# A change to a kernel

A Trainium2 kernel in raw Bass. Each change is traced through the code before it is run; then its result is given, and at the end why.

## The inputs

From the reference program:

~~~python
D_MODEL = 1024
BATCH = 1
SEQ = 256
DEPTH = 2
DEC_BATCH = 1
DEC_SEQ = 32
PAST_LEN = 512
CHUNK = 64
N_A = DEPTH // 2
N_B = DEPTH - N_A
HEAD_DIM = 64
N_HEADS = D_MODEL // HEAD_DIM
DECAY_LORA = 64
AAA_LORA = 64
GATE_LORA = 128
N_GROUPS = 4
EXP_PER_GROUP = 4
N_EXPERTS = N_GROUPS * EXP_PER_GROUP
EXP_HIDDEN = 256
TOP_K_INNER = 2
Q_BLOCK = 128
FORGET_BIAS = 2.0
ALPHA = (2.0 * DEPTH) ** 0.25
BETA = (8.0 * DEPTH) ** -0.25
LN_EPS = 1e-5
GN_EPS = 64e-5
F32 = jnp.float32
kernel_name = 'yoco_rwkv7_fox_hmoe_step'
~~~

The reference program's inputs, by name, type and shape:

~~~text
x_prompt: float32 [1, 256, 1024]
x_sample: float32 [1, 32, 1024]
state_shift: float32 [1, 1, 1024]
state_wkv: float32 [1, 1, 16, 64, 64]
cache_k: float32 [1, 512, 16, 64]
cache_v: float32 [1, 512, 16, 64]
cache_logf: float32 [1, 512, 16]
c_prompt: float32 [1, 1024]
c_sample: float32 [1, 1024]
ada_w: float32 [2, 1024, 6144]
ada_b: float32 [2, 6144]
ln_g: float32 [2, 2, 1024]
ln_b: float32 [2, 2, 1024]
a_mu: float32 [1, 6, 1024]
a_w_rkv: float32 [1, 3, 1024, 1024]
a_w0: float32 [1, 1024]
a_w1: float32 [1, 1024, 64]
a_w2: float32 [1, 64, 1024]
a_a0: float32 [1, 1024]
a_a1: float32 [1, 1024, 64]
a_a2: float32 [1, 64, 1024]
a_g1: float32 [1, 1024, 128]
a_g2: float32 [1, 128, 1024]
a_k_k: float32 [1, 1024]
a_k_a: float32 [1, 1024]
a_r_k: float32 [1, 16, 64]
a_lnx_g: float32 [1, 1024]
a_lnx_b: float32 [1, 1024]
a_w_o: float32 [1, 1024, 1024]
kv_w: float32 [1024, 2048]
f_w: float32 [1024, 16]
f_b: float32 [16]
b_wq: float32 [1, 1024, 1024]
b_wo: float32 [1, 1024, 1024]
rg_w: float32 [2, 1024, 4]
rg_b: float32 [2, 4]
re_w: float32 [2, 1024, 16]
re_b: float32 [2, 16]
exp_wg: float32 [2, 16, 1024, 256]
exp_wu: float32 [2, 16, 1024, 256]
exp_wd: float32 [2, 16, 256, 1024]
~~~

## The kernel

This version passes the check below. Parts that the changes do not touch are left out, as marked.

~~~python
from contextlib import ExitStack
import concourse.bass as bass
import numpy as np
from concourse import mybir
F32 = mybir.dt.float32
I32 = mybir.dt.int32
ALU = mybir.AluOpType
ACT = mybir.ActivationFunctionType
AX = mybir.AxisListType.X
P = 128
D, KT = 1024, 8
TP, TS = 256, 32
T = TP + TS
NTT = 3
TOK = (128, 128, 32)
# ... lines 16 to 18 left out
NG, EPG, NE = 4, 4, 16
FH = 256
C = 64
TROWS = 384
JMAX = 8
# ... lines 24 to 29 stand in the diff
ACOL = KT * T
GC = 2 * T
NGRP = 4
WCOL = KT * 512
ECOL = KT * 512 + 2 * D
NSLOT = 4
ADA_SLOTS = 24
ADA_TURN = 4
ADA_TURNS = ADA_SLOTS // ADA_TURN
# ... lines 39 to 41 left out
VEC = {n: i * KT for i, n in enumerate(
# ... lines 43 to 57 left out
class Chain:
    def __init__(self, eng, sem):
        self.eng, self.sem, self.base, self.k, self.turn, self.per = eng, sem, 0, 0, None, 0
    def did(self, ins):
        self.k += 1
        return ins.then_inc(self.sem, 1)
    def settle(self):
        at = self.base + self.k
        self.eng.wait_ge(self.sem, at if self.turn is None else self.turn * self.per + at)
    def link(self, ins):
        self.did(ins)
        self.settle()
    def until(self, mark):
        self.eng.wait_ge(self.sem, self.base + mark)
    def enter(self, turn, per):
        self.base, self.k, self.turn, self.per = self.base + self.k, 0, turn, per
# ... lines 74 to 106 left out
        self.at = {}
# ... lines 108 to 124 left out
    before, last = {}, {}
    for job, b0 in BANK.items():
        banks = range(b0, b0 + (2 if job[:-1] == "KR" else 1))
        before[job] = sorted({last[b] for b in banks if b in last})
# ... lines 129 to 163 left out
    before, last = {}, {}
    for job, b0 in ABANK.items():
        banks = range(b0, b0 + (2 if job[:-1] in ("S", "SS", "ST") else 1))
        before[job] = sorted({last[b] for b in banks if b in last})
# ... lines 168 to 171 left out
def build(nc, I, O):
    ctx = ExitStack()
    with ctx:
# ... lines 175 to 184 left out
        ring = sb("ring", [P, 2 * WCOL])
# ... lines 186 to 188 left out
        TBL = sb("TBL", [P, NE * 4], I32)
        IDXJ = [sb(f"IDXJ{b}", [P, 4], I32) for b in range(2)]
        JI = [sb(f"JI{i}", [1, 28], I32) for i in range(2)]
# ... lines 192 to 198 left out
        arena = sb("arena", [P, ARENA])
        ps = ctx.enter_context(nc.psum_tensor("ps", [P, 8, 512], F32))
# ... lines 201 to 204 left out
        def cut(a, n):
            assert a + n <= ARENA, (a, n, ARENA)
            return arena[:, a:a + n]
        def act_flat(i):
            return cut(i * ACOL, ACOL)
        def acts(i):
            return act_flat(i).rearrange("p (k t) -> p k t", k=KT)
# ... lines 212 to 214 left out
        def co(name, rows=P, cols=P):
            return con[0:rows, CONST[name]:CONST[name] + cols]
        ident, ones = co("ident"), co("ones")
# ... lines 218 to 233 left out
        zsum_, ssum, lnm2 = (lnw[:, i * T:(i + 1) * T] for i in range(3))
        lnmu, lnr = zsum_, ssum
# ... lines 236 to 242 left out
        at = [10 * ACOL]
        def take(n):
            at[0] += n
            return cut(at[0] - n, n)
# ... lines 247 to 268 left out
        stP = [pairs(take(512)) for _ in range(2)]
        assert at[0] <= ARENA - 512
        def wkv_tokens(i):
            return (TP, TS) if i == 0 else ((i - 1) * C, C)
# ... lines 273 to 276 left out
        at = [7 * ACOL]
        vt = take(2 * D).rearrange("p (j d) -> p j d", j=2)
        vtS = take(D)
        Pp = [[take(384) for _ in range(2)] for _ in range(2)]
        PT = [[take(384) for _ in range(2)] for _ in range(2)]
        Ps, PsT, PsT5 = ([take(n) for _ in range(2)] for n in (NKEY, 512, 128))
        CK, CV = ([take(1024) for _ in range(2)] for _ in range(2))
        sm = take(32)
        nF = take(T)
        nFS = take(NKEY)
# ... lines 287 to 300 stand in the diff
        at = [5 * ACOL]
        RT = take(16 * NTT * 16).rearrange("p (a b) -> p a b", a=16)
        JT = take(8 * JMAX * 16).rearrange("p (a b) -> p a b", a=8)
        LG = take(NTT * 20).rearrange("p (i n) -> p i n", i=NTT)
        lgf = take(T)[0:20]
        assert at[0] <= 6 * ACOL
        at = [2 * ACOL]
        xselT = [take(512) for _ in range(2)]
# ... lines 309 to 314 stand in the diff
                return cut((6 * ACOL, 6 * ACOL + WCOL, 3 * ACOL, 11 * ACOL)[j], WCOL)
            if turn == 3:
                return er[0][:, 0:WCOL] if j == ADA_TURN - 1 else cut(ARENA - 512 - NSLOT * ECOL + j * WCOL, WCOL)
# ... lines 318 to 324 stand in the diff
            lora2_done lora2_act kk_sq norm_mm norm_root bc_mm kk_ready ka_ready decay_ready pre_ready prod_ready norm_inv bonus_mm bonus_done
# ... lines 326 to 332 stand in the diff
            o_ydve o_scat o_over z_in0 z_in1 zsum zt_mm zt_free
            fw_in attn_small f_mm f_act f_neg f_scan nf_ready kv_out logf_out g_in0 g_in1 att_mm att_dve att_act
            out_done o_free passed dve_ch act_ch pool_ch""".split()
# ... lines 336 to 339 left out
        def constant(eng):
            eng.sem_inc(s["passed"], 1)
        def further(eng, layer):
            n = eng.value_load(JI[layer][0:1, 24:25], min_val=0, max_val=JMAX // 2)
            before = eng.value_load(JI[0][0:1, 24:25], min_val=0, max_val=JMAX // 2) if layer else 0
            return n, before
        @block.sync
        def _(sp):
            sp.dma_start(vec[:], I["vecs"]).then_inc(s["consts_in"], 16)
            sp.dma_start(con[:], I["consts"]).then_inc(s["consts_in"], 16)
            sp.dma_start(small[:], I["small"]).then_inc(s["consts_in"], 16)
            sp.dma_start(act_flat(A_X), I["x"]).then_inc(s["x_in"], 16)
            def weights(slot, j):
                sp.dma_start(wslot[j].rearrange("p k n -> p (k n)"),
                             I["w"][bass.ds(slot, 1)].rearrange("a p n -> p (a n)")).then_inc(wready[j], 16)
# ... lines 355 to 357 left out
            def ada_weights(turn, j):
                sp.dma_start(ada_buf(turn, j), I["w"][turn * ADA_TURN + j]).then_inc(s[f"ada_in{j}"], 16)
# ... lines 360 to 363 left out
            sp.dma_start(lw, I["lora"]).then_inc(s["lora_in"], 16)
# ... lines 365 to 367 left out
            for turn in (1, 2):
                for j in range(ADA_TURN):
                    if turn > 1 or j:
                        sp.wait_ge(s["ada_done"], turn * ADA_TURN + j)
                    ada_weights(turn, j)
            sp.wait_ge(s["ada_done"], 3 * ADA_TURN)
# ... lines 374 to 381 left out
            def gate_up_dma(e, layer):
                sp.dma_start(er[e % NSLOT][:, 0:WCOL], I["experts"][e + layer * NE][:, 0:WCOL])\
                    .then_inc(s[f"e_in{e % NSLOT}"], 16)
            def down_dma(e, layer):
                sp.dma_start(er[e % NSLOT][:, WCOL:ECOL], I["experts"][e + layer * NE][:, WCOL:ECOL])\
                    .then_inc(s[f"e_dn{e % NSLOT}"], 16)
            def moe_loads(layer):
                sp.dma_start(rw[:], I["rw"][layer]).then_inc(s["rw_in"], 16)
# ... lines 390 to 400 left out
                for e in range(NSLOT, NE):
                    sp.wait_ge(s["gu_mm"], layer * NE + e - NSLOT + 1)
                    gate_up_dma(e, layer)
                    sp.wait_ge(s["dn_mm"], layer * NE + e - NSLOT + 1)
# ... lines 405 to 407 left out
                with sp.If(np_ > 0):
                    with sp.Fori(0, np_) as j:
                        sp.wait_ge(s["o_dn"], (before + j) * 2 + AHEAD)
                        for b in range(2):
                            sp.wait_ge(s["dn_mm"], (layer + 1) * NE - NSLOT + 1 + b)
# ... lines 413 to 426 stand in the diff
            for piece in range(4 * ADA_TURN, ADA_SLOTS):
                if piece > 4 * ADA_TURN:
                    sp.wait_ge(s["ada_done"], piece)
                ada_weights(piece // ADA_TURN, piece % ADA_TURN)
            half(7, 0)
            sp.wait_ge(s["ada_done"], ADA_SLOTS)
            moe_loads(1)
            sp.wait_ge(s["x_ready"], 4 * KT)
# ... lines 435 to 442 left out
        def _(pe):
            mm = nc.tensor.matmul
# ... lines 445 to 463 left out
            def ada_slot(turn, j):
                pe.wait_ge(s[f"ada_in{j}"], 16 * (turn + 1))
                if turn in (2, 4, 5) and j == 0:
                    pe.wait_ge(s["mod_ready"], turn * ADA_TURN)
                if turn == 4 and j == 0:
                    pe.wait_ge(s["f_neg"], 1)
                buf = ada_buf(turn, j)
                w = buf.rearrange("p (k q n) -> p k q n", k=2, q=4)
                for k in range(2):
                    for q in range(4):
                        last = mm(ps[32 * q:32 * q + 32, ADA_BANK[turn], :], c2[:, 2 * j + k, :], w[:, k, q, :],
                                  start=j == 0 and k == 0, stop=j == ADA_TURN - 1 and k == 1)
                last.then_inc(s["ada_done"], 1)
            def ada_columns(turn):
                pe.wait_ge(s["ada_rows"], turn + 1)
                if turn:
                    pe.wait_ge(s["mod_ready"], turn * ADA_TURN)
# ... lines 481 to 526 left out
            project(0, mixed(0), ready=lambda k: pe.wait_ge(s["mix_ready"], k + 1))
# ... lines 528 to 658 left out
            for k in range(KT):
# ... lines 660 to 662 left out
                mm(ps[:, k % 4, 0:T], co("bones"), acts(A_A)[:, k, :], start=True, stop=True)\
                    .then_inc(s["bonus_mm"], 1)
            pe.wait_ge(s["bonus_done"], KT)
            for k in range(KT):
                if k >= 4:
                    pe.wait_ge(s["gn_cent"], k - 3)
                mm(ps[:, k % 4, 0:T], co("bmean"), acts(A_Y)[:, k, :], start=True, stop=True)\
# ... lines 670 to 672 left out
            for k in range(KT):
                if k >= 4:
                    pe.wait_ge(s["gn_rstd"], k - 3)
                mm(ps[:, k % 4, 0:T], co("bmean"), acts(A_A)[:, k, :], start=True, stop=True)\
# ... lines 677 to 692 stand in the diff
                for k in range(KT):
                    pe.wait_ge(s["h_ready"], H0 + 2 * KT * layer + k + 1)
                    pe.wait_ge(s["hs_ready"], KT * layer + k + 1)
                    last = mm(ps[0:20, 0, 0:T], r[:, k, :], Hh[:, k, :], start=k == 0, stop=k == KT - 1)
                last.then_inc(s["lg_mm"], 1)
                pe.wait_ge(s["lg_act"], layer + 1)
                for i, n in enumerate(TOK):
                    last = tr(ps[0:n, 1, i * 20:(i + 1) * 20], lgf[:, i * P:i * P + n], 20)
                last.then_inc(s["lg_t"], 1)
                for i, n in enumerate(TOK):
# ... lines 703 to 708 left out
                mask = RT[:, 8, :].rearrange("p (i e) -> p i e", i=3)
                for i, n in enumerate(TOK):
                    o = ps[:, 0, i * 16:(i + 1) * 16]
                    for i2 in range(i):
                        mm(o, ones, mask[:, i2, :], start=i2 == 0, stop=False)
# ... lines 714 to 733 stand in the diff
                    return last
                def gate_up(slot, b):
                    for k in range(KT):
                        o = k % 4 * P + k // 4 * C
                        for j in range(2):
                            last = mm(ps[64 * j:64 * j + 64, 2 + b, 0:256], xselT[b][:, o:o + C],
# ... lines 740 to 743 left out
                def down(slot, b):
                    for f in range(2):
                        for n in range(2):
                            last = mm(ps[64 * n:64 * n + 64, 4 + b, :], hidT[b][:, f * C:(f + 1) * C],
# ... lines 748 to 750 left out
                def step_t(e):
                    pe.wait_ge(s[f"gath{e % NSLOT}"], 16 * (layer * NE // NSLOT + e // NSLOT + 1))
                    rows_in(xsel[e % NSLOT], e % 2).then_inc(s["xt_mm"], 1)
                def step_u(e):
                    pe.wait_ge(s[f"e_in{e % NSLOT}"], 16 * (layer * NE // NSLOT + e // NSLOT + 1))
                    pe.wait_ge(s["xt_act"], n0 + e + 1)
                    gate_up(e % NSLOT, e % 2).then_inc(s["gu_mm"], 1)
# ... lines 758 to 760 left out
                def step_d(e):
                    pe.wait_ge(s["ht2_ready"], n0 + e + 1)
                    pe.wait_ge(s[f"e_dn{e % NSLOT}"], 16 * (layer * NE // NSLOT + e // NSLOT + 1))
                    if n0 + e >= 2:
                        pe.wait_ge(s["y_dve"], n0 + e - 1 + AHEAD)
                    down(e % NSLOT, e % 2).then_inc(s["dn_mm"], 1)
                step_t(0)
                for e in range(NE):
# ... lines 769 to 774 stand in the diff
                step_d(NE - 1)
                pe.wait_ge(s["jobs_ready"], layer + 1)
                np_, base = further(pe, layer)
                with pe.If(np_ > 0):
                    with pe.Fori(0, np_) as j:
# ... lines 780 to 790 left out
                        pe.wait_ge(s["y_dve"], (layer + 1) * NE + AHEAD)
                        pe.wait_ge(s["o_ydve"], n * 2 + AHEAD)
                        for b in range(2):
# ... lines 794 to 802 stand in the diff
                        pe.wait_ge(s["zsum"], 2 * layer + k // 4 + 1)
                    if c >= 4:
                        pe.wait_ge(s["zt_free"], c - 3)
# ... lines 806 to 818 stand in the diff
            fwv = fw.rearrange("p (k n) -> p k n", k=KT)
            for k in range(KT):
                last = mm(ps[0:80, 7, 0:T], fwv[:, k, :], X[:, k, :], start=k == 0, stop=k == KT - 1)
# ... lines 822 to 824 left out
            Q, Kf, Vf = acts(A_Q), acts(A_KO), acts(A_VO)
            n16 = (slice(0, 16), slice(64, 80))
            def attend(job):
# ... lines 828 to 831 left out
                if name[:3] == "ada":
                    ada_slot(t, int(name[3]))
# ... lines 834 to 935 left out
        def _(dve):
            V = nc.vector
            ch = Chain(dve, s["dve_ch"])
            did, settle, link = ch.did, ch.settle, ch.link
# ... lines 940 to 972 left out
            dve.wait_ge(s["mod_ready"], ADA_TURN)
# ... lines 974 to 976 left out
            dve.sem_inc(s["mod_go"], 1)
# ... lines 978 to 1007 left out
            dve.sem_inc(s["decay_ready"], 1)
# ... lines 1009 to 1021 left out
            for k in range(KT):
# ... lines 1023 to 1025 left out
                dve.sem_inc(s["kk_ready"], 1)
                did(V.tensor_tensor(B[:, k, :], KK[:, k, :], A[:, k, :], ALU.mult))
            settle()
            dve.sem_inc(s["pre_ready"], 1)
            def chunk_mask(name):
                return bc(con[:, CHUNK[name]:CHUNK[name] + 64], 1, [P, KT, 64])
            def wkv(job):
                name, i = job[:-1], int(job[-1])
                if name == "mod":
                    parts(i)
                    if i == 2:
                        dve.wait_ge(s["mod_ready"], 3 * ADA_TURN)
# ... lines 1038 to 1055 left out
                elif name in ("D", "E16", "E32"):
                    made("L")
                    out, mask = {"D": ("Da", "d16"), "E16": ("E16", "e16"), "E32": ("E32", "e32")}[name]
# ... lines 1059 to 1080 left out
                elif name in ("KQ", "RK"):
# ... lines 1082 to 1084 left out
                    a, mask = {"KQ": (0, "up64"), "RK": (1, "upi64")}[name]
# ... lines 1086 to 1111 left out
            dve.sem_inc(s["prod_ready"], 1)
            for k in range(KT):
# ... lines 1114 to 1116 left out
                dve.sem_inc(s["bonus_done"], 1)
                did(V.tensor_scalar(K[:, k, :], K[:, k, :], v("lnx_b", k), None, ALU.add))
            for k in range(KT):
                dve.wait_ge(s["gn_mean"], k + 1)
                did(V.tensor_tensor(Y[:, k, :], Y[:, k, :], ps[:, k % 4, 0:T], ALU.subtract))
                settle()
                dve.sem_inc(s["gn_cent"], 1)
            mark = {}
            for i in range(KT + 2):
                for step, k in enumerate((i, i - 1, i - 2)):
# ... lines 1127 to 1131 left out
                    elif step == 1:
                        ch.until(mark[0, k])
                        did(V.scalar_tensor_tensor(Y[:, k, :], Y[:, k, :], v("lnx_g", k), K[:, k, :],
                                                   ALU.mult, ALU.add))
                    else:
                        ch.until(mark[1, k])
# ... lines 1138 to 1156 stand in the diff
                                                   Z[:, k, a:b], ALU.mult, ALU.add))
                    settle()
                    dve.sem_inc(freed, 1)
# ... lines 1160 to 1165 stand in the diff
                dve.wait_ge(s["ln_mu"], n + 1)
                dve.wait_ge(s["ln_sq"], KT * (n + 1))
                for k in range(2):
                    center(k)
                dve.wait_ge(s["ln_m2"], n + 1)
                dve.wait_ge(s["ln_var"], n + 1)
                link(V.scalar_tensor_tensor(lnr, ps[:, 5, 0:T], LN_EPS, lnm2, ALU.add, ALU.subtract))
# ... lines 1173 to 1190 stand in the diff
                did(V.tensor_copy(L3[0:TS, 2, :], ps[0:TS, 1, 40:60]))
                settle()
                gl = L3[:, :, 0:NG]
                def row(i, n):
                    return RT[:, i, 0:NTT * n].rearrange("p (i n) -> p i n", i=NTT)
                def col(i, j):
                    return RT[:, i, NTT * j:NTT * (j + 1)]
                def b3(x, n):
                    return bc(x, 2, [P, NTT, n])
                def first_max(vals, n, mx, eq, out, cn, vm):
                    link(V.tensor_reduce(mx, vals, AX, ALU.max))
                    link(V.tensor_tensor(eq, vals, b3(mx, n), ALU.is_equal))
                    link(V.tensor_tensor(eq, eq, bc(cn, 1, [P, NTT, n]), ALU.mult))
# ... lines 1204 to 1208 left out
                mask, posE, pr = row(8, NE), row(9, NE), row(10, NE)
                first_max(gl, NG, gmax, eq4, gsel, c4, vm)
                link(V.tensor_tensor(ex, gl, b3(gmax, NG), ALU.subtract))
                dve.sem_inc(s["rt_exp_in"], 1)
# ... lines 1213 to 1222 left out
                dve.sem_inc(s["rt_exp_in"], 1)
                link(V.tensor_tensor(mask, oh1, oh2, ALU.add))
                dve.sem_inc(s["mask_ready"], 1)
# ... lines 1226 to 1232 left out
                val = VAL[:].rearrange("p (i e c) -> p i e c", i=NTT, e=NE)
# ... lines 1234 to 1240 left out
                link(V.scalar_tensor_tensor(place, ps[:, 0, 0:48].rearrange("p (i e) -> p i e", i=NTT), 1.0, mask,
                                            ALU.add, ALU.mult))
                def select(g):
                    if 4 * layer + g >= 2:
                        dve.wait_ge(s["sel_mm"], 4 * layer + g - 1)
                    n4 = [P, NTT, 4, C]
                    V.tensor_tensor(SEL[g % 2].rearrange("p (i e j) -> p i e j", i=NTT, e=4),
# ... lines 1248 to 1270 stand in the diff
                    dve.wait_ge(s["tbl_scat"], 96)
                for r, (oh, w) in enumerate(((oh1, w1), (oh2, w2_))):
                    link(V.tensor_tensor(pr, oh, posE, ALU.mult))
                    link(V.tensor_reduce(dm, pr, AX, ALU.add))
# ... lines 1275 to 1277 left out
                    settle()
                dve.sem_inc(s["ent_ready"], 1)
                cnt = JT[0:1, 7, 0:16]
                J = [JT[0:1, i, 0:16] for i in range(3)]
                link(V.tensor_scalar(J[0], cnt, float(C), None, ALU.is_gt))
                for n in range(2, 5):
                    link(V.scalar_tensor_tensor(J[0], cnt, float(n * C), J[0], ALU.is_gt, ALU.add))
                link(V.tensor_tensor_scan(J[1], ones[0:1, 0:16], J[0], 0.0, ALU.mult, ALU.add))
                link(V.tensor_tensor(J[2], J[1], J[0], ALU.subtract))
# ... lines 1287 to 1306 left out
                dve.sem_inc(s["jobs_ready"], 1)
# ... lines 1308 to 1320 left out
                def step_d(e):
                    dve.wait_ge(s["dn_mm"], n0 + e + 1)
                    if n0 + e >= NSLOT:
                        dve.wait_ge(s[f"z_scat{e % NSLOT}"], 16 * ((n0 + e) // NSLOT))
                    weighted(e % 2, ysel[e % NSLOT], TBL[:, 4 * e + 2:4 * e + 3]).then_inc(s["y_dve"], 1)
                for e in range(NE):
                    step_u(e)
# ... lines 1328 to 1333 stand in the diff
                    with dve.Fori(0, np_) as j:
                        n = base + j
                        for b in range(2):
                            dve.wait_ge(s["o_silu"], n * 2 + b + 1)
# ... lines 1338 to 1346 left out
                for h in range(2):
                    c = slice(h * 512, (h + 1) * 512)
                    dve.wait_ge(s[f"z_in{h}"], 48 * (layer + 1))
# ... lines 1350 to 1352 left out
                    dve.sem_inc(s["zsum"], 1)
# ... lines 1354 to 1359 left out
            dve.wait_ge(s["mod_ready"], 4 * ADA_TURN)
            one_more((1, 1))
            dve.sem_inc(s["mod_go"], 1)
            dve.wait_ge(s["f_mm"], 1)
            link(V.tensor_scalar(lft[0][0:80, :], ps[0:80, 7, 0:T], small[0:80, 0:1], None, ALU.add))
            dve.sem_inc(s["f_neg"], 1)
            dve.wait_ge(s["f_act"], 1)
            link(V.scalar_tensor_tensor(lfo[0:80, :], lft[0][0:80, :], 0.0, lft[1][0:80, :], ALU.min, ALU.subtract))
            dve.sem_inc(s["f_scan"], 1)
# ... lines 1369 to 1380 left out
            dve.sem_inc(s["nf_ready"], 1)
# ... lines 1382 to 1438 left out
        def _(act):
            Ac = nc.scalar.activation
            ch = Chain(act, s["act_ch"])
            did, settle, link = ch.did, ch.settle, ch.link
            act.wait_ge(s["consts_in"], 48)
            Ac(csig[:], vec[:, VEC_C:VEC_C + 2 * KT], ACT.Sigmoid).then_inc(s["csig_done"], 1)
            def rows_of(turn):
                if turn:
                    act.wait_ge(s["ada_t"], turn + AHEAD)
                act.wait_ge(s["ada_done"], (turn + 1) * ADA_TURN)
# ... lines 1449 to 1543 left out
            def layer_norm(n):
                Z, layer = acts(ZB[n]), n // 2
                for k in range(KT):
                    act.wait_ge(s["z_ready"], KT * n + k + 1)
                    Ac(acts(SQB[n])[:, k, :], Z[:, k, :], ACT.Square).then_inc(s["ln_sq"], 1)
                act.wait_ge(s["ln_mean"], n + 1)
                Ac(lnmu, ps[:, 4, 0:T], ACT.Copy).then_inc(s["ln_mu"], 1)
                act.wait_ge(s["ln_mu"], n + 1)
                Ac(lnm2, lnmu, ACT.Square).then_inc(s["ln_m2"], 1)
                act.wait_ge(s["ln_inv"], n + 1)
                Ac(lnr, lnr, ACT.Sqrt).then_inc(s["ln_rstd"], 1)
                for k in range(KT):
                    act.wait_ge(s["u_ready"], KT * n + k + 1)
                    if n % 2:
                        Ac(X[:, k, :], Z[:, k, :], ACT.Identity, scale=v(f"g{layer}1", k), bias=v(f"b{layer}1", k))\
                            .then_inc(s["x_ready"], 1)
# ... lines 1560 to 1562 left out
            def moe(layer):
# ... lines 1564 to 1578 left out
                Ac(RT[:, 15, 21:24], RT[:, 15, 18:21], ACT.Exp).then_inc(s["rt_exp_out"], 1)
# ... lines 1580 to 1608 left out
                for i in range(NSLOT):
                    act.wait_ge(s[f"z_scat{i}"], 16 * (n0 + NE) // NSLOT)
                zr = zbuf[layer].rearrange("(r t h) d -> t r h d", r=2, h=2)
                for h in range(2):
                    for i, n in enumerate(TOK):
                        act.dma_start(zin[0:n, i, :, h * 512:(h + 1) * 512], zr[i * P:i * P + n, :, h, :])\
                            .then_inc(s[f"z_in{h}"], 16)
# ... lines 1616 to 1625 left out
            act.wait_ge(s["x_ready"], 2 * KT)
# ... lines 1627 to 1632 left out
            Ac(lft[1][0:80, :], lft[1][0:80, :], ACT.Ln, bias=ones[0:80, 0:1]).then_inc(s["f_act"], 1)
# ... lines 1634 to 1699 left out
        def _(pool):
            Pl = nc.gpsimd
            for n in ONE_AHEAD:
                pool.sem_inc(s[n], AHEAD)
            Pl.dma_start(ENT[:], I["ent"]).then_inc(s["tbl_fill"], 16)
            for layer in range(2):
                Pl.dma_start(tbl[layer], I["tbl0"]).then_inc(s["tbl_fill"], 16)
# ... lines 1707 to 1712 left out
            def wkv(job):
# ... lines 1714 to 1718 left out
                elif name == "kx":
                    pool.wait_ge(s["wkv_dve"], DVE_TURN.after(i, "bx"))
                    ins = Pl.tensor_tensor(B["kx"][:, :, 0:n], acts(A_K)[:, :, t0:t0 + n], B["kx"][:, :, 0:n], ALU.mult)
                elif name == "rx":
                    pool.wait_ge(s["wkv_act"], ACT_TURN.after(i, "e3"))
                    ins = Pl.tensor_tensor(B["rx"][:, :, 0:n], acts(A_R)[:, :, t0:t0 + n], B["rx"][:, :, 0:n], ALU.mult)
                else:
                    pool.wait_ge(s["wkv_dve"], DVE_TURN.after(i, "D"))
                    ins = Pl.tensor_tensor(B["X"], B["Da"], bc64(con[:, CHUNK["id64"]:CHUNK["id64"] + 64]), ALU.add)
# ... lines 1728 to 1731 left out
            Pl.dma_start(stS.rearrange("p k n -> p (k n)"), I["state"]).then_inc(s["st_in"], 16)
            for job in WKV_POOL:
                wkv(job)
            for n, i in (("swkv", 0), ("pwkv", 4)):
                pool.wait_ge(s["wkv_dve"], DVE_TURN.after(i, "S"))
                Pl.dma_start(O[n], state_out(i).rearrange("p k n -> p (k n)")).then_inc(s["st_out"], 16)
# ... lines 1738 to 1747 stand in the diff
                    pool.wait_ge(s["u_ready"], KT * n + k + 1)
                    Pl.tensor_scalar(Hh[:, k, TP:T], Z[:, k, TP:T], folded(layer, 0, k, 1), folded(layer, 1, k, 1),
                                     ALU.mult, ALU.add).then_inc(s["hs_ready"], 1)
                for k in range(KT):
                    Pl.tensor_scalar(X[:, k, :], Z[:, k, :], v(f"g{layer}0", k), v(f"b{layer}0", k), ALU.mult, ALU.add)\
                        .then_inc(s["x_ready"], 1)
            def moe(layer):
                def places():
                    pool.wait_ge(s["tbl_fill"], 48)
                    pool.wait_ge(s["ent_ready"], layer + 1)
                    for r in range(2):
                        for i, n in enumerate(TOK):
                            Pl.indirect_dma_start(out=tbl[layer],
# ... lines 1761 to 1765 left out
                def gather(x, idx, done):
                    Pl.indirect_dma_start(out=x, out_offset=None, in_=hbuf[layer],
                                          in_offset=bass.IndirectOffsetOnAxis(ap=idx, axis=0),
                                          bounds_check=2 * T - 1, oob_is_err=False).then_inc(done, 16)
                def scatter(y, idx, done):
                    Pl.indirect_dma_start(out=zbuf[layer],
                                          out_offset=bass.IndirectOffsetOnAxis(ap=idx, axis=0),
                                          in_=y, in_offset=None,
                                          bounds_check=4 * T - 1, oob_is_err=False).then_inc(done, 16)
                n0 = layer * NE
                def fetch(e):
                    if e >= NSLOT:
                        pool.wait_ge(s["xt_mm"], n0 + e - NSLOT + 1)
                    gather(xsel[e % NSLOT], TBL[:, 4 * e:4 * e + 1], s[f"gath{e % NSLOT}"])
                def send(e):
                    pool.wait_ge(s["y_dve"], n0 + e + 1 + AHEAD)
                    scatter(ysel[e % NSLOT], TBL[:, 4 * e + 1:4 * e + 2], s[f"z_scat{e % NSLOT}"])
                def fetch_jobs(j, n):
                    for b in range(2):
                        row = pool.value_load(JI[layer][0:1, bass.ds(j * 2 + (12 + b), 1)], min_val=0,
                                              max_val=NE * TROWS - C)
                        for h in range(2):
                            Pl.dma_start(IDXJ[b][64 * h:64 * h + 64], tbl[layer][bass.ds(row, C), 4 * h:4 * h + 4])\
                                .then_inc(s["oidx"], 16)
                    pool.wait_ge(s["oidx"], n * 64 + 64 * (layer + 1))
                    constant(pool)
# ... lines 1792 to 1804 stand in the diff
                    if e == 2:
                        pool.wait_ge(s["tbl_scat"], 96 * (layer + 1))
                        pool.wait_ge(s["jobs_ready"], layer + 1)
# ... lines 1808 to 1813 stand in the diff
                    with pool.Fori(0, np_) as j:
                        n = base + j
                        for b in range(2):
# ... lines 1817 to 1820 left out
                        pool.sem_inc(s["o_free"], 1)
                        fetch_jobs(j + 1, n + 1)
                for b in range(2):
                    pool.wait_ge(s[f"o_gath{b}"], (np_ + base) * 16 + 16 * (layer + 1))
# ... lines 1825 to 1832 stand in the diff
                    pool.wait_ge(s["att_mm"], APE_TURN.after(g - 2, "SO"))
                for dst, src in ((CK, "ck"), (CV, "cv")):
                    Pl.dma_start(dst[g % 2], I[src][g]).then_inc(s[f"g_in{g % 2}"], 16)
# ... lines 1836 to 1838 left out
def kernel(x_prompt, x_sample, state_shift, state_wkv, cache_k, cache_v, cache_logf, c_prompt,
# ... lines 1840 to 1845 left out
    def fm(a):
        a = np_(a).reshape(-1, D)
# ... lines 1848 to 1935 left out
    arrays, I = {}, {}
    for n, a in A.items():
# ... lines 1938 to 1941 left out
        I[n] = nc.dram_tensor("in_" + n, a.shape, mybir.dt.from_np(a.dtype), kind="ExternalInput").ap()
# ... lines 1943 to 1957 left out
~~~

## The check

Each version is built for the chip and then run in the instruction-level simulator with its race detector on. The run must end, and the outputs must be finite and agree with the reference within bounds. A version can fail by a data race, a semaphore race, a deadlock, NaN or inf, wrong values, a read of memory that it has not written, or a refusal by the build. The simulator fills memory that was never written with NaN and refuses most reads of bytes that still belong to an earlier tile. The race detector takes semaphore waits and drains, with what follows from them, as order. Queue order serves between TensorE's matmuls and transposes, except in the row-tile case below; on another engine it does not order a compute instruction's write after an earlier compute instruction's read, whatever the distance. It also counts as data races, when nothing orders them, two engines on one PSUM bank and 32-partition quadrant, reads included; two matmuls from different row tiles of one tiling mode into one bank and quadrant; and two Pool instructions in which different Q7 cores both read or both write the same 16 partitions, the cores being counted from each operand's start partition. A wait on an engine's compute instruction covers its earlier compute instructions. Most reads of SBUF or PSUM bytes last written under another tensor's name are refused, padding included.

## Change 1, to the kernel above

~~~diff
--- before.py
+++ after.py
@@ -24,6 +24,7 @@
 NO_ROW = 4000
 BIG = 1e30
 AHEAD = 1
+OWN = 5
 ALPHA = 4.0 ** 0.25
 DECAY = float(np.exp(-0.5))
 LN_EPS, GN_EPS = 1e-5, 64e-5
@@ -287,14 +288,13 @@
         clf, lfo = take(PAST), take(T)
         lft = [take(T) for _ in range(3)]
         assert at[0] <= 14 * ACOL
-        fw = cut(2 * ACOL + 6 * D, KT * 80)
         A_Q, A_KO, A_VO, A_O = 4, 3, 5, 1
         er = [cut(ARENA - 512 - (s + 1) * ECOL, ECOL) for s in range(NSLOT)]
         assert ARENA - 512 - NSLOT * ECOL >= 6 * ACOL and ARENA - 512 - ECOL >= 14 * ACOL
+        fw = er[0][:, WCOL:WCOL + KT * 80]
         ewgu = [e[:, 0:WCOL].rearrange("p (k n) -> p k n", k=KT) for e in er]
         ewd = [e[:, WCOL:ECOL].rearrange("p (f n) -> p f n", f=2) for e in er]
-        at = [2 * ACOL]
-        SEL = [take(NTT * 4 * C) for _ in range(2)]
+        at = [2 * ACOL + 2 * NTT * 4 * C]
         htok = take(3 * D).rearrange("p (i d) -> p i d", i=3)
         at = [2 * ACOL]
         zin = take(6 * D).rearrange("p (i r d) -> p i r d", i=3, r=2)
@@ -309,6 +309,7 @@
         ysel = [take(512) for _ in range(NSLOT)]
         yselJ = [take(512) for _ in range(2)]
         hsil, hid, hidT = ([take(P) for _ in range(2)] for _ in range(3))
+        SEL = [take(NTT * 4 * C) for _ in range(2)]
         assert at[0] <= 5 * ACOL
         def ada_buf(turn, j):
             if turn == 0:
@@ -318,7 +319,7 @@
             return ring[:, 0:WCOL] if turn < 3 else er[0][:, 0:WCOL]
         xsel = [ring[:, WCOL + n * 512:WCOL + (n + 1) * 512] for n in range(NSLOT)]
         xselJ = [ring[:, WCOL + n * 512:WCOL + (n + 1) * 512] for n in range(NSLOT, NSLOT + 2)]
-        ZB, SQB = (4, 5, 4, 5), (5, 1, 5, 1)
+        ZB, SQB = (4, 5, 4, 5), (3, 1, 3, 1)
         names = """consts_in x_in lora_in rw_in wready0 wready1
             ada_in0 ada_in1 ada_in2 ada_in3 mod_go xx_edge ada_done ada_rows ada_t csil_ready
             csig_done mod_ready h_ready mix_ready tile_done tile_free shift_out lora1_done lora1_act
@@ -326,7 +327,7 @@
             st_in st_out
             wkv_mm wkv_dve wkv_act wkv_pool
             gn_mean gn_cent gn_sq gn_var gn_rstd yo_ready
-            z_ready ln_sum ln_ssum ln_sq ln_mean ln_mu ln_m2 ln_var ln_inv ln_rstd u_ready x_ready hs_ready
+            z_ready ln_sum ln_ssum ln_cent ln_sq ln_mean ln_mu ln_m2 ln_var ln_inv ln_rstd u_ready x_ready hs_ready
             lg_mm lg_act lg_t ht_mm ht_evac hbuf_out rt_exp_in rt_exp_out mask_ready pos_mm
             jobs_ready ent_ready tbl_fill tbl_scat sel_ready sel_mm tbl_ready cnt_mm e_in0 e_in1 e_in2 e_in3 e_dn0 e_dn1 e_dn2 e_dn3 gath0 gath1 gath2 gath3 xt_mm gu_mm silu_done
             xt_act hid_ready ht2_mm ht2_ready dn_mm y_dve z_scat0 z_scat1 z_scat2 z_scat3 o_in0 o_in1 oidx o_gath0 o_gath1 o_xt_mm o_xta o_gu o_silu o_hid o_ht_mm o_ht o_dn
@@ -413,14 +414,13 @@
                             ej = sp.value_load(JI[layer][0:1, bass.ds(j * 2 + b, 1)], min_val=0, max_val=NE - 1)
                             expert_dma(b, ej, layer, s[f"o_in{b}"])
             moe_loads(0)
+            for h in range(2):
+                sp.wait_ge(s[f"z_in{h}"], 48)
             half(4, 0)
-            sp.wait_ge(s["dn_mm"], NE)
-            for j in range(ADA_TURN - 1):
-                ada_weights(3, j)
-            sp.wait_ge(s["zsum"], 2)
             sp.wait_ge(s["o_over"], 2)
             half(4, 1)
-            ada_weights(3, ADA_TURN - 1)
+            for j in range(ADA_TURN):
+                ada_weights(3, j)
             for n in range(10, 14):
                 half(n // 2, n % 2)
             sp.wait_ge(s["tile_done"], 48)
@@ -677,16 +677,20 @@
                     .then_inc(s["gn_var"], 1)
             project(3, lambda k: acts(A_KK)[:, k, :], ready=lambda k: pe.wait_ge(s["yo_ready"], k + 1))
             def layer_norm(n):
+                if n % 2:
+                    add_squares(n, KT - 2)
                 pe.wait_ge(s["ln_sum"], n + 1)
                 mm(ps[:, 4, 0:T], co("mean"), zsum_, start=True, stop=False)
                 pe.wait_ge(s["z_ready"], KT * (n + 1))
                 mm(ps[:, 4, 0:T], co("mean"), acts(ZB[n])[:, KT - 1, :], start=False, stop=True)\
                     .then_inc(s["ln_mean"], 1)
-                pe.wait_ge(s["ln_ssum"], n + 1)
-                mm(ps[:, 5, 0:T], co("mean"), ssum, start=True, stop=False)
-                pe.wait_ge(s["ln_sq"], KT * (n + 1))
-                mm(ps[:, 5, 0:T], co("mean"), acts(SQB[n])[:, KT - 1, :], start=False, stop=True)\
-                    .then_inc(s["ln_var"], 1)
+                if not n % 2:
+                    pe.wait_ge(s["ln_ssum"], n // 2 + 1)
+                    mm(ps[:, 5, 0:T], co("mean"), ssum, start=True, stop=False)
+                add_squares(n, KT - 1).then_inc(s["ln_var"], 1)
+            def add_squares(n, k):
+                pe.wait_ge(s["ln_sq"], KT * n + k + 1)
+                return mm(ps[:, 5, 0:T], co("mean"), acts(SQB[n])[:, k, :], start=k == 0, stop=k == KT - 1)
             def moe(layer):
                 pe.wait_ge(s["rw_in"], 16 * (layer + 1))
                 r = rw[:].rearrange("p (k n) -> p k n", k=KT)
@@ -714,20 +718,22 @@
                     last = mm(o, co("up")[0:n, :], mask[0:n, i, :], start=i == 0, stop=True)
                 last.then_inc(s["pos_mm"], 1)
                 pe.wait_ge(s["ht_evac"], 6 * (layer + 1))
-                for i, n in enumerate(TOK):
-                    last = mm(ps[:, 6, 448:464], ones[0:n, :], mask[0:n, i, :], start=i == 0, stop=i == 2)
-                last.then_inc(s["cnt_mm"], 1)
                 val = VAL[:].rearrange("p (i e c) -> p i e c", i=NTT, e=NE)
-                for g in range(4):
+                def tables(g):
                     pe.wait_ge(s["sel_ready"], 4 * layer + g + 1)
                     sel = SEL[g % 2].rearrange("p (i e j) -> p i e j", i=NTT, e=4)
                     for e4 in range(4):
                         e = 4 * g + e4
                         for i, n in enumerate(TOK):
                             for r in HALF:
-                                last = mm(ps[r, 6 if g == 0 else 7, 4 * e:4 * e + 3], sel[0:n, i, e4, :],
+                                last = mm(ps[r, 6 + g % 2, 4 * e:4 * e + 3], sel[0:n, i, e4, :],
                                           val[0:n, i, e, :], start=i == 0, stop=i == 2)
                     last.then_inc(s["sel_mm"], 1)
+                tables(0)
+                for i, n in enumerate(TOK):
+                    last = mm(ps[:, 7, 448:464], ones[0:n, :], mask[0:n, i, :], start=i == 0, stop=i == 2)
+                last.then_inc(s["cnt_mm"], 1)
+                tables(1)
                 def rows_in(x, b):
                     for q in range(4):
                         last = tr(ps[:, b, q * P:(q + 1) * P], x[:, q * P:(q + 1) * P], P)
@@ -769,6 +775,8 @@
                     if e + 1 < NE:
                         step_t(e + 1)
                     step_u(e)
+                    if e < 2:
+                        tables(2 + e)
                     if e:
                         step_d(e - 1)
                     step_h(e)
@@ -794,9 +802,6 @@
                             pe.wait_ge(s["o_ht"], n * 2 + b + 1)
                             down(b, b).then_inc(s["o_dn"], 1)
                     pe.wait_ge(s["o_ydve"], (np_ + base) * 2 + AHEAD)
-                if layer == 0:
-                    for j in range(ADA_TURN - 1):
-                        ada_slot(3, j)
                 for k in range(KT):
                     c = layer * KT + k
                     if k % 4 == 0:
@@ -806,13 +811,15 @@
                     for i, n in enumerate(TOK):
                         last = tr(ps[:, k % 4, i * P:i * P + n], zin[0:n, i, 0, k * P:(k + 1) * P], n)
                     last.then_inc(s["zt_mm"], 1)
+                    if k > 1:
+                        add_squares(2 * layer + 1, k - 2)
             layer_norm(0)
             moe(0)
             layer_norm(1)
             def last_of_turn(tile):
-                if tile == 2:
-                    ada_slot(3, ADA_TURN - 1)
-                if tile == 3:
+                if tile < ADA_TURN:
+                    ada_slot(3, tile)
+                if tile == 4:
                     ada_columns(3)
             project(4, lambda k: X[:, k, :], ready=lambda k: pe.wait_ge(s["x_ready"], KT + k + 1), then=last_of_turn)
             pe.wait_ge(s["fw_in"], 16)
@@ -1138,19 +1145,19 @@
                         V.tensor_tensor(KK[:, k, :], Y[:, k, :], G[:, k, :], ALU.mult).then_inc(s["yo_ready"], 1)
                     mark[step, k] = ch.k
             def scaled_x(n):
+                if n:
+                    dve.wait_ge(s["x_ready"], KT * n)
                 link(V.tensor_scalar(act_flat(ZB[n]), act_flat(A_X), ALPHA, None, ALU.mult))
             def residual(n, layer, comp, tiles, freed, first):
                 Z = acts(ZB[n])
                 if not n % 2:
                     scaled_x(n)
                 for k in range(KT):
-                    if k == 2:
-                        did(V.tensor_tensor(zsum_, Z[:, 0, :], Z[:, 1, :], ALU.add))
-                    elif k > 2:
-                        did(V.tensor_tensor(zsum_, zsum_, Z[:, k - 1, :], ALU.add))
-                    if k == KT - 1:
-                        settle()
-                        dve.sem_inc(s["ln_sum"], 1)
+                    if k > 1 and not n % 2:
+                        did(V.tensor_tensor(zsum_, Z[:, 0, :] if k == 2 else zsum_, Z[:, k - 1, :], ALU.add))
+                        if k == KT - 1:
+                            settle()
+                            dve.sem_inc(s["ln_sum"], 1)
                     dve.wait_ge(tiles, first + k + 1)
                     for st, (a, b) in enumerate(STREAMS):
                         did(V.scalar_tensor_tensor(Z[:, k, a:b], ps[:, k % 4, a:b], m(layer, comp, k, st),
@@ -1160,6 +1167,10 @@
                     dve.sem_inc(s["z_ready"], 1)
             def layer_norm(n):
                 Z, cent = acts(ZB[n]), []
+                if not n % 2:
+                    dve.wait_ge(s["ln_sq"], KT * n + 1)
+                    for x in (LG, RT, JI[n // 2][:]):
+                        did(V.memset(x, 0))
                 def center(k):
                     did(V.tensor_tensor(Z[:, k, :], Z[:, k, :], lnmu, ALU.subtract))
                     cent.append(ch.k)
@@ -1173,18 +1184,17 @@
                 link(V.tensor_scalar(lnr, lnr, LN_EPS, None, ALU.max))
                 V.reciprocal(lnr, lnr).then_inc(s["ln_inv"], 1)
                 for k in range(KT):
-                    if k + 2 < KT:
+                    if k + 2 < OWN:
                         center(k + 2)
-                    ch.until(cent[k])
                     if k == 0:
                         dve.wait_ge(s["ln_rstd"], n + 1)
+                    if k < OWN:
+                        ch.until(cent[k])
+                    else:
+                        dve.wait_ge(s["ln_cent"], (KT - OWN) * n + k - OWN + 1)
                     V.tensor_tensor(Z[:, k, :], Z[:, k, :], lnr, ALU.mult).then_inc(s["u_ready"], 1)
-                dve.wait_ge(s["x_ready"], KT * (n + 1))
             def moe(layer):
                 L3 = LG
-                did(V.memset(LG, 0.0))
-                did(V.memset(RT, 0.0))
-                did(V.memset(JI[layer][:], 0))
                 settle()
                 dve.wait_ge(s["lg_t"], layer + 1)
                 did(V.tensor_copy(L3[:, 0:2, :], ps[:, 1, 0:40].rearrange("p (i n) -> p i n", i=2)))
@@ -1248,23 +1258,24 @@
                                     place[:, :, 4 * g:4 * g + 4].unsqueeze(3).to_broadcast(n4),
                                     slots1.unsqueeze(1).unsqueeze(1).to_broadcast(n4), ALU.is_equal)\
                         .then_inc(s["sel_ready"], 1)
-                def table(g, a, b):
-                    dve.wait_ge(s["sel_mm"], 4 * layer + g)
-                    t4, p4 = (x.rearrange("p (e c) -> p e c", c=4)[:, a:b, :]
-                              for x in (TBL[:], ps[:, 6 if a == 0 else 7, 0:64]))
+                def table(g):
+                    dve.wait_ge(s["sel_mm"], 4 * layer + g + 1)
+                    t4, p4 = (x.rearrange("p (e c) -> p e c", c=4)[:, 4 * g:4 * g + 4, :]
+                              for x in (TBL[:], ps[:, 6 + g % 2, 0:64]))
                     did(V.tensor_scalar(t4[:, :, 0:2], p4[:, :, 0:2], norow, None, ALU.add))
                     did(V.tensor_copy(t4[:, :, 2].bitcast(F32), p4[:, :, 2]))
                     settle()
                     dve.sem_inc(s["tbl_ready"], 1)
+                dve.wait_ge(s["x_ready"], KT * (2 * layer + 1))
                 select(0)
                 select(1)
-                table(1, 0, 4)
+                table(0)
                 select(2)
+                table(1)
                 select(3)
                 link(V.tensor_tensor(posE, place, bc(cE, 1, [P, NTT, NE]), ALU.add))
-                table(4, 4, NE)
                 dve.wait_ge(s["cnt_mm"], layer + 1)
-                did(V.tensor_copy(JT[0:1, 7, 0:16], ps[0:1, 6, 448:464]))
+                did(V.tensor_copy(JT[0:1, 7, 0:16], ps[0:1, 7, 448:464]))
                 settle()
                 ent = ENT[:].rearrange("p (i r w) -> p i r w", i=3, r=2)
                 if layer:
@@ -1328,6 +1339,8 @@
                     if e:
                         step_d(e - 1)
                     step_h(e)
+                    if e < 2:
+                        table(2 + e)
                 step_d(NE - 1)
                 np_, base = further(dve, layer)
                 with dve.If(np_ > 0):
@@ -1738,10 +1751,15 @@
             ch = Chain(pool, s["pool_ch"])
             def layer_norm(n):
                 Z, Q, layer = acts(ZB[n]), acts(SQB[n]), n // 2
+                total, x, ready, done = (zsum_, Z, "z_ready", "ln_sum") if n % 2 else (ssum, Q, "ln_sq", "ln_ssum")
                 for k in range(1, KT - 1):
-                    pool.wait_ge(s["ln_sq"], KT * n + k + 1)
-                    ch.link(Pl.tensor_tensor(ssum, Q[:, 0, :] if k == 1 else ssum, Q[:, k, :], ALU.add))
-                pool.sem_inc(s["ln_ssum"], 1)
+                    pool.wait_ge(s[ready], KT * n + k + 1)
+                    ch.link(Pl.tensor_tensor(total, x[:, 0, :] if k == 1 else total, x[:, k, :], ALU.add))
+                pool.sem_inc(s[done], 1)
+                pool.wait_ge(s["ln_mu"], n + 1)
+                pool.wait_ge(s["ln_sq"], KT * (n + 1))
+                for k in range(OWN, KT):
+                    Pl.tensor_tensor(Z[:, k, :], Z[:, k, :], lnmu, ALU.subtract).then_inc(s["ln_cent"], 1)
                 if n % 2:
                     return
                 for k in range(KT):
@@ -1792,13 +1810,11 @@
                     for b in range(2):
                         gather(xselJ[b], IDXJ[b][:, 0:1], s[f"o_gath{b}"])
                 pool.wait_ge(s["hbuf_out"], 48 * (layer + 1))
-                pool.wait_ge(s["tbl_ready"], 2 * layer + 1)
+                pool.wait_ge(s["tbl_ready"], 4 * layer + 1)
                 for e in range(NSLOT):
                     fetch(e)
                 places()
-                if layer == 0:
-                    Pl.dma_start(fw, I["fw"]).then_inc(s["fw_in"], 16)
-                pool.wait_ge(s["tbl_ready"], 2 * layer + 2)
+                pool.wait_ge(s["tbl_ready"], 4 * layer + 2)
                 for e in range(NSLOT, NSLOT + 2):
                     fetch(e)
                 for e in range(NE):
@@ -1808,6 +1824,8 @@
                         np_, base = further(pool, layer)
                         fetch_jobs(0, base)
                     if e + NSLOT + 2 < NE:
+                        if (e + NSLOT + 2) % 4 == 0:
+                            pool.wait_ge(s["tbl_ready"], 4 * layer + (e + NSLOT + 2) // 4 + 1)
                         fetch(e + NSLOT + 2)
                     send(e)
                 with pool.If(np_ > 0):
@@ -1825,8 +1843,9 @@
                     pool.sem_inc(s["o_over"], 1)
             layer_norm(0)
             moe(0)
+            Pl.dma_start(fw, I["fw"]).then_inc(s["fw_in"], 16)
             layer_norm(1)
-            pool.wait_ge(s["x_ready"], 2 * KT)
+            pool.wait_ge(s["ada_done"], 4 * ADA_TURN)
             Pl.dma_start(clf[0:16, :], I["clf"]).then_inc(s["attn_small"], 16)
             for g in range(NGRP):
                 if g >= 2:
~~~

### Trace

1. Hunks in order.
 - Adds `OWN = 5`.
 - `fw` moves to `er[0][:, WCOL:WCOL+640]`. `SEL` moves from 2*ACOL to behind `hidT`; `htok` keeps its address.
 - `SQB` becomes (3,1,3,1). Semaphore `ln_cent` is new.
 - SP: `half(4,0)` waits on `z_in0/1`; all four turn-3 ada pieces follow `half(4,1)`.
 - PE: odd layer norms sum squares in bank 5 by `add_squares`. Tables use bank 6 + g%2, the count goes to bank 7, and tables 2 and 3 go inside the expert loop. `ada_slot(3,·)` goes into `project(4)`.
 - DVE: memsets move into `layer_norm`; the end `x_ready` wait moves into `scaled_x`; centring is split; `table(g)` runs per group.
 - Pool: sums Z for odd n and centres k=5..7; `tbl_ready` waits are per group; the `fw` load comes after `moe(0)`; `clf` waits on `ada_done`.

2. Space. ACOL = 8*288 = 2304. From 4608: xselT 1024, ysel 2048, yselJ 1024, the hidden triples 768, SEL 1536, total 6400. The end is 11008, and the assert allows 11520. `fw` needs 640 of the 2048 columns behind WCOL in er[0].

3. SEL now covers 9472..11008, inside acts(4) (9216..11520), which is Z for n=0 and n=2. Does `select(0)` overwrite Z while Pool still reads it for X? `dve.wait_ge(s["x_ready"], KT * (2 * layer + 1))` requires 8, then 24. Pool's Hh reads precede its X instructions and are covered by the wait on the later ones. PE's logits wait on `h_ready`, and DVE has waited on `lg_t`. Closed. xselT, ysel and htok (6144..9216) miss SEL. `zin` (4608..10752) covers it but is loaded after every scatter, hence after `sel_mm`.

4. SEL reuse. `select(2)` waits for sel_mm 1, `select(3)` for 2; in layer 1, `select(0)` waits for 3 and `select(1)` for 4. SEL[0] is read by tables(0) and tables(2), so these counts fit.

5. Banks 6 and 7, layer 0. tables(0) writes bank 6; DVE reads it after sel_mm 1 while PE writes the count and tables(1) in bank 7. tables(2) rewrites bank 6 after sel_ready 3, which `select(2)` posts after the settle inside `table(0)`. tables(3) rewrites bank 7 after sel_ready 4, posted after `table(1)` settled.
 The count is read from bank 7 *after* `select(3)`. Can tables(3) collide with that read? sel_ready 4 alone permits it. PE reaches tables(3) at e=1, after `step_h(0)`; DVE's hidden product for expert 0 follows the count copy and its `settle()`. The body of PE's `step_h` is left out; the names `hid_ready` and `ht2_mm` imply the wait, as its input is DVE's product. No printed line contradicts this.

6. Does `step_h` share banks 6/7 with the late tables? Its bank and columns are left out. PE order at e=0 is tables(2), `step_d` skipped, `step_h(0)`; DVE order is `step_h(0)`, then `table(2)`. DVE takes the transposes before reading the table, and a further PE `step_h` into the same bank needs DVE's later product. Clearing of written bits does no harm to finished groups: the Trainium skill's PSUM page says a first matmul clears bits, not data. Column overlap cannot be checked here.

7. Table consumers. Pool: tbl_ready 1 then experts 0..3; 2 then 4 and 5; at e=2 fetch(8) waits for 3; at e=6 fetch(12) waits for 4. Experts 6 and 7 are in table 1. Layer 1 adds 4. DVE makes table 2 after its step_h(0), which needs no expert past 1. No cycle: PE's tables(2) waits only for `select(2)`.

8. Sums for n odd. Pool adds Z0..Z6 (z_ready 10 first when n=1) and PE adds Z7. DVE centres only after `ln_mu`, which follows ln_mean and ln_sum, so Z is not altered under the sum. Old readers of `lnmu`: DVE's own are past, since z_ready comes after a settle; Pool's are its own centres, themselves met by DVE through `ln_cent`; ACT's Square is met by DVE through `ln_m2`. For n=2, DVE's `zsum_` write follows `scaled_x`'s wait for x_ready 16. `ln_sum` alternates DVE and Pool, each increment being causally after the last.

9. Squares. In the zt loop k=2..7 adds squares 0..5, then 6, the mean matmuls in bank 4, and 7: eight matmuls, start at 0, stop at 7. For even n, `ssum` starts and square 7 stops; `ln_ssum` reaches 1 then 2, matching `n // 2 + 1`. Bank 5 previously held `down` output; ln_sq follows z_ready, which follows DVE's reads. The wait for square k-2 needs only zt tile k-2, already issued.

10. Split centring. DVE does 0..4, Pool 5..7. Counts are 3n+1..3n+3 against `(KT - OWN) * n + k - OWN + 1`. Pool waits for ln_mu and all eight squares, so PE's and ACT's Z reads are over. `cent` has five entries, indexed only for k<5.

11. Memsets. LG and RT lie in acts(5), which SQB formerly used for even n; that explains the move to 3. The memset waits for ACT's first square, the instruction that formerly wrote acts(5), so it inherits that ordering. Is acts(3) dead then at n=0 and n=2? If `A_KK` were 3, project(3) would still read it; the index definitions are left out. At n=2 acts(3) held K, and DVE/PE attention is past; any DMA of K out of it is not shown. htok's later write over acts(3) follows `ln_var`, so the squares are consumed.

12. The end `x_ready` wait removed from DVE. After n=0 the route work writes RT, LG, JT, not Z; SEL has its wait. After n=1 the PE project waits x_ready through 16 before a first tile finishes, so evacuation over acts(5) is ordered. `scaled_x(1)` waits for 8.

13. `fw` over expert down weights in er[0]. Pool's last `send` waits for y_dve 17 (AHEAD included), hence dn_mm 16. Overflow jobs use er slots too, but Pool's job wait lines are partly out. Ada piece (3,3) uses only columns 0..4095 of er[0]; pieces 0..2 fill 12288 columns, exactly er[3] and er[2]. Layer-1 expert loads follow ada_done 24, and `ada_slot(4,0)` waits on `f_neg`, after fw's matmuls.

14. SP ada loads: z_in at 48 implies scatters, y_dve and dn_mm 16; `o_over` 2 covers the jobs. The removed dn_mm and zsum waits are thereby implied. Pool's CK buffers overlap the ada pieces; `ada_done` 16 closes that and implies x_ready 16. Tiles 0..3 run the slots, columns at tile 4; rows_of(3) waits for 16, given at tile 3, before PE waits on `ada_rows`. ACT's place for rows_of(3) is left out, but four banks let PE reach tile 3.

15. Weighing: no printed line yields a failure. The riskiest new access is SEL over Z in acts(4), closed by the `x_ready` wait before `select(0)`. Residual doubt rests on the unseen owner of acts(3) and the columns of `step_h`. The forecast is a pass.

Verdict before the run: it passes the check (chance of passing: 72 in 100).

### Result

The version passed the check. It also gave the right result on a Trainium2 chip.

## Why change 1 passed

A near version failed with a data race:

~~~text
RaceCondition: Single-core race (core 0)
WRITE(arena) without proper synchronization with prior op WRITE(arena) that updates ada_in2 to 64, but this WRITE only waited on ada_in2 >= 48. Both are SDMA packets (numbered per (queue, engine) ring, over the whole run, in the order their producers registered them): prior is packets on HWDGE queue of SP (qSPDynamicHW) engines 0,1,2,3,4,5,6,7,8,9,10,11,12,13,14,15 (#64 on engine 0); current is packets on SWDGE queue 0 (qPoolDynamic) engines 0,1,2,3,4,5,6,7,8,9,10,11,12,13,14,15 (#60 on engine 0): different DMA queues, and nothing but a waited semaphore orders packets across queues. Remedy: wa [cut]
[cut]
~~~

From that version to this one:

~~~diff
--- before.py
+++ after.py
@@ -1846,5 +1846,5 @@
             Pl.dma_start(fw, I["fw"]).then_inc(s["fw_in"], 16)
             layer_norm(1)
-            pool.wait_ge(s["x_ready"], 2 * KT)
+            pool.wait_ge(s["ada_done"], 4 * ADA_TURN)
             Pl.dma_start(clf[0:16, :], I["clf"]).then_inc(s["attn_small"], 16)
             for g in range(NGRP):
~~~

The easiest place to break is Pool's first writes into the attention buffers after `layer_norm(1)`. This change moves the turn-3 ada work. Slots 0..2 formerly ran before the `zin` transposes, so `x_ready` at 16 implied that they were done; now `last_of_turn` runs all four inside `project(4)`, after `x_ready` has reached 16. SP loads the pieces after `half(4,1)` into arena columns that Pool's later loads reuse.

`pool.wait_ge(s["ada_done"], 4 * ADA_TURN)` keeps it right. `ada_done` reaches 16 only after slot (3,3), and each slot first waits `ada_in{j}` >= 16 * (3 + 1) = 64. It also implies the old wait, since the first tile needs `x_ready` at 8 + 7 + 1 = 16.

The near version still waited on `x_ready` there. Its message names an SP packet raising `ada_in2` to 64, which is piece (3,2), against a Pool packet that had waited only to 48, the turn-2 count. The Pool write is likely a `CK` load; the message does not name it. The rule comes from the message and from the Trainium skill's DMA page: only a waited completion semaphore orders DMAs across queues.

The trace in hindsight. The forecast was right. Step 14 decided it: "`ada_done` 16 closes that and implies x_ready 16". Recounted, both halves hold. The closing step ranked SEL over Z as riskiest, while the near run shows the `ada_done` wait was the one at stake; the SEL reasoning itself stands.

One claim of step 14 is false: the removed `zsum` wait is not implied. DVE raises `zsum` only after its own wait on `z_in{h}`, so `z_in` at 48 and `o_over` at 2 say nothing of it. This did no harm to the ada pieces: `zin` ends at column 10752, and the expert slots they fill start no lower than 6 * ACOL = 13824. In step 3, `zin` overlaps SEL rather than covering it, since 10752 < 11008; the ordering given there still serves. The space sum (4608 + 6400 = 11008), the `sel_mm` counts, the eight squares, the three Pool centres and `y_dve` 17 all recount.

Steps 5 and 6 rested on `step_h`, step 11 on the owner of acts(3), step 13 on job lines and step 14 on ACT's `rows_of(3)`, all left out. The pass settles these doubts for the checked run.

To carry over. When a change moves the consumer of a DMA-loaded buffer later, check that the wait guarding the next DMA into those bytes on another queue still implies that consumer; if not, wait on the consumer's own semaphore.
